# A change to a kernel

A Trainium2 kernel in Tile. Each change is traced through the code before it is run; then its result is given, and at the end why.

## The inputs

From the reference program:

~~~python
D_MODEL = 1024
BATCH = 1
SEQ = 256
DEPTH = 2
GRID_W = 64
CTX_LEN = 256
N_BRANCH = 4
BRANCH_W = 256
ML_HEADS = 4
ML_DH = 64
ML_CHUNK = 128
CONV_W = 3
DA_HEADS = 4
DA_DK = 32
DA_DV = 64
Q_BLOCK = 128
ROPE_BASE = 10000.0
FN_GROUPS = 4
FN_GD = 64
SG_GROUPS = 4
SG_GD = 64
SG_CHUNK = 128
D_FF = 2816
EPS = 1e-6
COL_SIZES = (2 * ML_HEADS * ML_DH, ML_HEADS * ML_DH, ML_HEADS * ML_DH, 4 * ML_HEADS,
             2 * DA_HEADS * DA_DK, 2 * DA_HEADS * DA_DK, DA_HEADS * DA_DV,
             FN_GROUPS * FN_GD, SG_GROUPS * SG_GD, SG_GROUPS * SG_GD, N_BRANCH * D_MODEL)
IN_WIDTH = sum(COL_SIZES)
kernel_name = 'hybrid_mlstm_diffattn_fnet_sgu_dit_trunk'
_first_inputs = setup_inputs
_narrow_inputs = setup_inputs
~~~

The reference program's inputs, by name, type and shape:

~~~text
x: float32 [1, 256, 1024]
c: float32 [1, 1024]
ctx: float32 [1, 256, 1024]
c_ctx: float32 [1024]
w_ada: float32 [2, 1024, 6144]
b_ada: float32 [2, 6144]
norm_g: float32 [2, 4, 1024]
w_in: float32 [2, 1024, 6672]
ml_conv_w: float32 [2, 3, 512]
ml_conv_b: float32 [2, 512]
ml_gate_b: float32 [2, 2, 2, 4]
ml_norm: float32 [2, 256]
da_lam: float32 [2, 4, 32]
da_subln: float32 [2, 64]
sg_norm: float32 [2, 256]
sg_w: float32 [2, 4, 128, 128]
sg_b: float32 [2, 4, 128]
w_branch: float32 [2, 4, 256, 1024]
w_out: float32 [2, 1024, 1024]
ffn_up: float32 [2, 1024, 5632]
ffn_conv_w: float32 [2, 3, 2816]
ffn_conv_b: float32 [2, 2816]
ffn_down: float32 [2, 2816, 1024]
~~~

## The kernel

This version passes the check below. Parts that the changes do not touch are left out, as marked.

~~~python
import math
from contextlib import ExitStack, contextmanager
import numpy as np
import concourse.bass as bass
import concourse.tile as tile
from concourse import mybir
from concourse._compat import with_exitstack
F32 = mybir.dt.float32
F32R = mybir.dt.float32r
I32 = mybir.dt.int32
AF = mybir.ActivationFunctionType
ALU = mybir.AluOpType
AX = mybir.AxisListType
PSUM = bass.MemoryType.PSUM
D = 1024
KD = 8
T = 512
FF = 2816
# ... lines 19 to 25 stand in the diff
V_G, V_BA, V_MW, V_MB, V_FW, V_FB, V_GB, V_END = 0, 32, 80, 92, 96, 162, 184, 185
B_ML, B_SG, B_SUB, B_LAM, B_END = 0, 256, 512, 576, 704
@with_exitstack
def trunk_kernel(ctx: ExitStack, tc: tile.TileContext, I, out):
    nc = tc.nc
    per = ctx.enter_context(tc.tile_pool(name="per", bufs=1))
    vp = ctx.enter_context(tc.tile_pool(name="vp", bufs=2))
    lp = ctx.enter_context(tc.tile_pool(name="lp", bufs=1))
    rawp = ctx.enter_context(tc.tile_pool(name="rawp", bufs=CFG["raw"]))
    hip = ctx.enter_context(tc.tile_pool(name="hip", bufs=CFG["hi"]))
    lop = ctx.enter_context(tc.tile_pool(name="lop", bufs=CFG["hi"]))
    hp = ctx.enter_context(tc.tile_pool(name="hp", bufs=1))
    tiny = ctx.enter_context(tc.tile_pool(name="tiny", bufs=4))
    wk = ctx.enter_context(tc.tile_pool(name="wk", bufs=2))
    mmp = ctx.enter_context(tc.tile_pool(name="mmp", bufs=CFG["mm"], space=PSUM))
    axp = ctx.enter_context(tc.tile_pool(name="axp", bufs=8 - CFG["mm"], space=PSUM))
    drp = ctx.enter_context(tc.tile_pool(name="drp", bufs=2, space=bass.MemoryType.DRAM))
    cst = per.tile([128, C_END], F32, name="cst")
    idr = per.tile([128, 36], F32R, name="idr")
    ident = cst[:, C_ID:C_ID + 128]
    onec = cst[:, C_ONE:C_ONE + 1]
    def aux(name="aux"):
        return axp.tile([128, 512], F32, tag="aux", name=name)
    def mmb(name="mm"):
        return mmp.tile([128, 512], F32, tag="mm", name=name)
    turn = [0.0, CFG["tb"]]
    todo = []
    sq = []
# ... lines 54 to 58 left out
    def open_ada(stack, side, ns):
        pool = stack.enter_context(tc.tile_pool(name="adap", bufs=1, side=side))
# ... lines 61 to 63 left out
    def init_ada(ad):
# ... lines 65 to 67 left out
        e = pool.tile([128, 1024], F32, name="ar", tag="ar", bufs=2)
        for st in range(ns):
            nc.scalar.activation(out=e, in_=scb[:, st, :], func=AF.Tanh, scale=0.5)
            nc.vector.scalar_tensor_tensor(out=scb[:, st, :], in0=e, scalar=1.0, in1=scb[:, st, :],
                                           op0=ALU.add, op1=ALU.mult)
    def tick(n=1, after=None):
        for _ in range(n):
            if todo:
                if after is None:
                    todo.pop(0)()
                else:
                    with tc.issue_after(after):
                        todo.pop(0)()
    def wload(src, n=1024):
        raw = rawp.tile([128, 1024], F32, tag="raw", name="raw")
        nc.sync.dma_start(out=raw[:, :n], in_=src)
        wn[0] += 1
        hpool, lpool = (hip, lop)
        if more and more_on and wn[0] % (CFG["hi"] + CFG["x1"]) >= CFG["hi"]:
            hpool, lpool = more
        hi = hpool.tile([128, 1024], F32R, tag="hi", name="hi")
        lo = lpool.tile([128, 1024], F32R, tag="lo", name="lo")
        with after(hold[0]):
            nc.scalar.copy(hi[:, :n], raw[:, :n])
# ... lines 92 to 96 left out
        e.tensor_tensor(out=lo[:, :n], in0=raw[:, :n], in1=hi[:, :n].bitcast(F32), op=ALU.subtract)
        return hi, lo
    def mm3(ps, a, b, start, stop):
        nc.tensor.matmul(ps, a[0], b[0], start=start, stop=False)
        nc.tensor.matmul(ps, a[0], b[1], start=False, stop=False)
        nc.tensor.matmul(ps, a[1], b[0], start=False, stop=stop)
    def gemm(ps, wt, act, c0, c1, ks=range(KD), w0=0, first=True, last=True):
        n = len(ks)
        for i, k in enumerate(ks):
            s = slice((w0 + i) * 128, (w0 + i + 1) * 128)
            mm3(ps, (wt[0][:, s], wt[1][:, s]), (act[k][0][:, c0:c1], act[k][1][:, c0:c1]),
                first and i == 0, last and i == n - 1)
# ... lines 109 to 111 left out
    def rsqrt(v, n, post=1.0):
        y = tiny.tile([128, 16], F32, tag="rs_y", name="rs_y")
# ... lines 114 to 136 left out
    def rstd_rows(st, n, spread=True):
        nt = n // 128
# ... lines 139 to 151 left out
        P["bv"] = lp.tile([128, B_END], F32, tag="bv", name="bv")
# ... lines 153 to 155 left out
    def ada_main(n, sct, pool):
        ps = aux("ada")
        for kh in range(2):
            raw = pool.tile([128, 1024], F32, tag="ada_w", name="ada_w", bufs=CFG["nst"])
            nc.sync.dma_start(out=raw, in_=I["w_ada"][n, kh])
            for j in range(4):
                at = nc.tensor.matmul(ps[32 * j:32 * j + 32, 0:256], sct[:, kh * 4 + j, :],
# ... lines 163 to 167 left out
    def ada_fin(n, sb, mod, vec):
        p2 = aux("ada2")
        for i in range(2):
            at = nc.tensor.matmul(p2[:, 2 * i:2 * i + 2], sb[:, i * 128:(i + 1) * 128], cst[:, C_SEL:C_SEL + 2],
# ... lines 172 to 177 left out
    def ada_row(ad, i, m, ns, mod, vec):
        pool, scb, junk = ad
        raw = pool.tile([128, 1024], F32, tag="ar", name="ar", bufs=2)
        nc.sync.dma_start(out=raw, in_=I["w_adaT"][i])
        for st in range(ns):
# ... lines 183 to 200 left out
    class Stat:
        def __init__(self, n, plan):
            self.n, self.plan, self.st, self.acc = n, plan, None, None
        def flush(self, last):
            first = self.st is None
# ... lines 206 to 211 left out
            t = wk.tile([128, 512], F32, tag="sq" if lone or p[k] != "n" else "acc", name="sq", bufs=2)
# ... lines 213 to 247 left out
        def take(self, m, ps, c0, c1, add=False, stat=False, i=0):
# ... lines 249 to 279 left out
    def x_to_tokens(pool):
        for t in range(2):
            xt.append(pool.tile([128, D], F32, name=f"xt{t}"))
# ... lines 283 to 288 left out
    def row_of(G, tag, scale):
        pt = aux("row")
# ... lines 291 to 311 left out
    class TokOut:
# ... lines 313 to 315 left out
        def mm(self, t, d, a, w, first, last):
# ... lines 317 to 321 left out
            jk = wk.tile([128, 512], F32, tag="sq", name="jk")
            nc.scalar.activation(out=jk, in_=self.acc[t][d], func=AF.Square, accum_out=self.ss[t][:, d:d + 1])
            y = wk.tile([128, 512], F32, tag="acc", name="yt")
# ... lines 325 to 350 left out
            jk = wk.tile([128, 512], F32, tag="sq", name="jk")
# ... lines 352 to 373 left out
    def start(stp):
# ... lines 375 to 387 left out
        ps = [mmb("f0"), mmb("f1")]
# ... lines 389 to 416 left out
        def shifted(i):
            ks = slice(2 * i, 2 * i + 2)
            nc.vector.tensor_copy(Bh[:, ks, :], mod[:, ks, :])
            nc.vector.tensor_tensor(out=Bl[:, ks, :], in0=mod[:, ks, :], in1=Bh[:, ks, :].bitcast(F32), op=ALU.subtract)
            for k in (2 * i, 2 * i + 1):
                for c0 in (0, 256):
                    s = c0 // 256
                    xk = x0[k][:, c0:c0 + 256]
                    nc.scalar.activation(out=h[k][0][:, c0:c0 + 256], in_=xk, func=AF.Identity, bias=mod[:, k, s:s + 1],
                                         scale=1.0)
# ... lines 427 to 445 left out
        nb = CFG["nb"]
        for j in range(7):
# ... lines 448 to 456 left out
            if j >= 3:
                if j >= 7 - nb:
                    bmain(j - 7 + nb)
                proj(j - 3)
        def bstep(i):
            bmain(nb + i)
            if i + nb <= 5:
                for q in range(4) if i + nb == 5 else []:
                    bproj(q)
            if i + nb == 5:
                bs = wk.tile([128, 512], F32, tag="t2", name="bs")[:, 0:256]
                nc.vector.tensor_scalar(out=bs[0:2, :], in0=pb[0][0:2, 0:256], scalar1=256.0, scalar2=None, op0=ALU.mult)
                pt = aux("bwt")
                for c in range(2):
                    nc.tensor.transpose(pt[:, 2 * c:2 * c + 2], bs[0:2, c * 128:(c + 1) * 128], ident[0:2, 0:2])
                nc.vector.tensor_copy(bw, pt[:, 0:4].rearrange("p (c s) -> p c s", c=2))
        return h, (ps, bstep, bw)
    def layer(l):
        last = l == 1
        Pl = P[l]
        vec, bv = Pl["vec"], Pl["bv"]
        load_layer2(l, Pl)
        lam_init = 0.8 - 0.6 * math.exp(-0.3 * l)
        TQ = 256 if last else 512
        NTQ = TQ // 128
        mod = mods[l]
        ns = 1 if last else 2
        i0 = 32 if last else -16
        if l == 1:
# ... lines 486 to 488 left out
            xtp = ctx.enter_context(tc.tile_pool(name="xtp", bufs=1, side="right"))
            for nm in ("hi2", "lo2"):
                more.append(ctx.enter_context(tc.tile_pool(name=nm, bufs=CFG["x1"], side="right")))
        with ExitStack() as es:
            es1 = ExitStack()
            zap = es.enter_context(tc.tile_pool(name="zap", bufs=1))
            es4 = ExitStack()
            if l == 0:
                h, pre = start(es4.enter_context(tc.tile_pool(name="stp", bufs=1)))
            brp = es1.enter_context(tc.tile_pool(name="brp", bufs=3, side="right"))
            za = [zap.tile([128, TQ], F32, name=f"za{m}", tag=f"za{m}") for m in range(KD)]
            z = []
            br = {}
            def new_br(g):
                br[g] = [(brp.tile([128, TQ], F32R, name=f"bh{k}", tag=f"bh{k}"),
                          brp.tile([128, TQ], F32R, name=f"bl{k}", tag=f"bl{k}")) for k in range(2)]
            def split_out(dst, src, scale=None):
                if scale is None:
                    nc.scalar.copy(dst[0], src)
                    nc.vector.tensor_tensor(out=dst[1], in0=src, in1=dst[0].bitcast(F32), op=ALU.subtract)
                else:
                    nc.scalar.activation(out=dst[0], in_=src, func=AF.Copy, scale=scale)
                    nc.vector.scalar_tensor_tensor(out=dst[1], in0=src, scalar=scale, in1=dst[0].bitcast(F32),
                                                   op0=ALU.mult, op1=ALU.subtract)
            def hot():
                return later(-CFG["hot"] if last else 0)
            def tm_proj(i, nt, take, wt=None):
                wt = wt or [wload(I["w_tm"][l, i, kh]) for kh in range(2)]
                for t2 in range(0, nt, 2):
                    ps = mmb()
                    for t in range(2):
                        c = (t2 + t) * 128
                        for k in range(KD):
                            w = wt[k // 4]
                            s = slice((k % 4) * 256, (k % 4 + 1) * 256)
                            mm3(ps[:, t * 256:(t + 1) * 256], (h[k][0][:, c:c + 128], h[k][1][:, c:c + 128]),
                                (w[0][:, s], w[1][:, s]), k == 0, k == KD - 1)
                    take(t2, ps.rearrange("p (t c) -> p t c", t=2))
            def finish_heads(g, hs, t2, wmul, wbc, post):
                sq = wk.tile([128, 512], F32, tag="t1", name="fsq")
                hv = hs[:, t2:t2 + 2, :].rearrange("p t (h d) -> p (t h) d", d=64)
                sv = sq.rearrange("p (a d) -> p a d", d=64)
                if CFG["fa"]:
                    nc.scalar.activation(out=sq.rearrange("p (t c) -> p t c", t=2), in_=hs[:, t2:t2 + 2, :], func=AF.Square)
                else:
                    nc.gpsimd.tensor_tensor(out=sv, in0=hv, in1=hv, op=ALU.mult)
                v = tiny.tile([128, 16], F32, tag="rs_v", name="rs_v")[:, :8]
                nc.vector.tensor_reduce(out=v, in_=sv, axis=AX.X, op=ALU.add)
                nc.vector.tensor_scalar(out=v, in0=v, scalar1=1.0 / 64, scalar2=EPS, op0=ALU.mult, op1=ALU.add)
                r = rsqrt(v, 8, post)
                nc.vector.tensor_tensor(out=sv, in0=hv, in1=r.rearrange("p (a o) -> p a o", o=1).to_broadcast([128, 8, 64]),
                                        op=ALU.mult)
                (nc.vector if CFG["fd"] else nc.gpsimd).tensor_tensor(out=wbc(sq), in0=wbc(sq), in1=wmul, op=ALU.mult)
                for k in range(2):
                    pt = aux("pt")
                    for t in range(2):
                        nc.tensor.transpose(pt[:, t * 128:(t + 1) * 128],
# ... lines 546 to 559 stand in the diff
                    gemm(ps[:, :TQ], wb, br[g], 0, TQ, ks=range(2), w0=2 * (m % 4))
                    o = za[m] if first else sig
                    at = nc.vector.scalar_tensor_tensor(out=o, in0=sig, scalar=1.0, in1=ps[:, :TQ], op0=ALU.add,
                                                        op1=ALU.mult)
                    if not first:
# ... lines 565 to 571 stand in the diff
                new_br(2)
                ft = w2.tile([128, 4, 256], F32, name="ft")
                dft = w2.tile([128, F_END], F32, name="dft")
                nc.sync.dma_start(out=dft, in_=I["dft"])
                def take_f(t2, ps):
                    with hot():
                        nc.scalar.copy(ft[:, t2:t2 + 2, :], ps)
                if pre is None:
                    fps = [mmb("f0")]
                    wt = [wload(I["w_tm"][l, 4, kh]) for kh in range(2)]
                    for k in range(KD):
                        for t in range(NTQ):
                            tm_k(fps[0], h, wt[k // 4], t, k)
                else:
                    fps, bstep, bw = pre
                    bstep(0)
                for i, ps in enumerate(fps):
                    take_f(2 * i, ps.rearrange("p (t c) -> p t c", t=2))
                ns_ = NTQ // 2
                PQ = []
                for k in range(2):
                    pq = w2.tile([128, ns_, 256], F32, name=f"PQ{k}")
                    ps = aux("f1").rearrange("p (s c) -> p s c", s=2)
                    for s in range(ns_):
# ... lines 596 to 598 left out
                        if pre is not None:
                            bstep(1 + 2 * k + s)
                    with hot():
                        nc.scalar.copy(pq, ps[:, 0:ns_, :])
                    PQ.append(pq)
                if pre is not None:
                    bstep(5)
                for k in range(2):
                    pq = PQ[k]
                    if pre is not None:
                        nc.vector.tensor_tensor(out=pq[:, :, 0:1], in0=pq[:, :, 0:1],
                                                in1=bw[:, k, :].rearrange("p (s o) -> p s o", o=1), op=ALU.add)
                    pl, pu = aux("f2"), aux("f3")
# ... lines 612 to 619 left out
                    with hot():
# ... lines 621 to 624 left out
            def mlstm():
                es2 = ExitStack()
                w2 = es2.enter_context(tc.tile_pool(name="w2", bufs=1, side="right"))
                new_br(0)
                Bt = w2.tile([128, T], F32, name="mlB", tag="mlB")
                NM = w2.tile([128, T], F32, name="mlNM")
                uem = w2.tile([128, 2, 4, 64], F32, name="uem")
                nc.gpsimd.memset(Bt, 0.0)
                nc.gpsimd.memset(NM, 0.0)
                Gt = w2.tile([128, 4, 2, 2, 32], F32, name="Gt", tag="mlU")
                nc.gpsimd.memset(Gt, 0.0)
                v1 = w2.tile([128, 4, 4, 65], F32, name="v1")
                nc.gpsimd.memset(v1[:, :, :, 64:65], 1.0)
                wt = [wload(I["w_v"][l, :, 816 * i:min(816 * i + 816, 2176)], min(816, 2176 - 816 * i)) for i in range(3)]
                for t in range(4):
                    ps = mmb("v")
                    c = t * 128
                    for k in range(KD):
                        w = wt[k // 3]
                        s = slice((k % 3) * 272, (k % 3 + 1) * 272)
                        mm3(ps[:, 0:272], (h[k][0][:, c:c + 128], h[k][1][:, c:c + 128]), (w[0][:, s], w[1][:, s]),
                            k == 0, k == KD - 1)
                    nc.vector.tensor_copy(Gt[:, t, :, :, 0:4], ps[:, 256:272].rearrange("p (a b c) -> p a b c", a=2, b=2))
                    nc.scalar.copy(v1[:, t, :, 0:64], ps[:, 0:256].rearrange("p (h d) -> p h d", d=64))
                ps = aux("pg")
                for t in range(4):
                    nc.tensor.transpose(ps[:, t * 128:(t + 1) * 128], Gt[:, t].rearrange("p a b c -> p (a b c)"), ident)
                U = w2.tile([128, T], F32, name="mlU", tag="mlU")
                G = wk.tile([128, 512], F32, tag="sq", name="mlG")
                nc.scalar.activation(out=G, in_=ps, func=AF.Identity, bias=vec[:, V_GB:V_GB + 1], scale=1.0)
                E1 = wk.tile([128, 512], F32, tag="t1", name="mlE")
                L1 = wk.tile([128, 512], F32, tag="t2", name="mlL")
                r = slice(64, 128)
                nc.vector.scalar_tensor_tensor(out=E1[r], in0=G[r], scalar=-1.0, in1=G[r], op0=ALU.mult, op1=ALU.min)
                nc.scalar.activation(out=E1[r], in_=E1[r], func=AF.Exp)
                nc.scalar.activation(out=E1[r], in_=E1[r], func=AF.Ln, bias=1.0, scale=1.0)
                nc.vector.scalar_tensor_tensor(out=L1[r], in0=G[r], scalar=0.0, in1=E1[r], op0=ALU.min, op1=ALU.subtract)
                def scans(dst, src, po, pi, d0, op0, op1, init):
                    for d in range(2):
# ... lines 664 to 671 left out
                        for q in range(2):
                            a = d0[i].to_broadcast([4, 256]) if d0 is not None else src[i, rng[q]]
# ... lines 674 to 676 left out
                L2 = wk.tile([128, 512], F32, tag="acc", name="mlL2", bufs=CFG["acc"])
# ... lines 678 to 683 left out
                EM = wk.tile([128, 512], F32, tag="t1", name="mlEM")
                nc.vector.tensor_tensor(out=EM[q], in0=NM[q], in1=Bt[q], op=ALU.subtract)
                nc.scalar.activation(out=EM[q], in_=EM[q], func=AF.Exp)
                pu = aux("pu")
                pv_ = pu.rearrange("p (a t c) -> p a t c", a=2, t=4)
                for a, src in enumerate((U, EM)):
# ... lines 690 to 694 left out
                NMr = [w2.tile([128, T], F32R, name=f"NMr{i}", tag=tg)[0:36] for i, tg in ((0, "mlB"), (1, "mlU"))]
                nc.vector.tensor_copy(NMr[0][:, :TQ], NM[q, :TQ])
                nc.vector.tensor_tensor(out=NMr[1][:, :TQ], in0=NM[q, :TQ], in1=NMr[0][:, :TQ].bitcast(F32), op=ALU.subtract)
                qk = []
                for j in range(4):
                    n = TQ if j < 2 else T
                    wt = wload(I["w_qk"][l, j])
                    ps = mmb("qk")
                    gemm(ps[:, :n], wt, h, 0, n)
                    w = lambda i: vec[:, V_MW + 4 * i + j:V_MW + 4 * i + j + 1]
                    a = w2.tile([128, n], F32, name=f"qk{j}")
                    nc.scalar.activation(out=a[:, :n], in_=ps[:, :n], func=AF.Identity, bias=vec[:, V_MB + j:V_MB + j + 1],
                                         scale=w(1))
# ... lines 708 to 713 left out
                    th = wk.tile([128, 512], F32, tag="sig", name="th")
                    nc.scalar.activation(out=th[:, :n], in_=a[:, :n], func=AF.Tanh, scale=0.5)
                    nc.vector.scalar_tensor_tensor(out=a[:, :n], in0=th[:, :n], scalar=1.0, in1=a[:, :n],
                                                   op0=ALU.add, op1=ALU.mult)
                    qk.append(a)
                wo = w2.tile([128, NTQ, 256], F32, name="wo")
                def take_o(t2, ps):
                    th = wk.tile([128, 512], F32, tag="t2", name="tho").rearrange("p (t c) -> p t c", t=2)
                    nc.scalar.activation(out=th, in_=ps, func=AF.Tanh, scale=0.5)
# ... lines 723 to 726 left out
                tm_proj(0, NTQ, take_o)
                hs = w2.tile([128, NTQ, 256], F32, name="hs")
                if last and CFG["xw"] == 0:
                    x_to_tokens(xtp)
                for hd in range(4):
                    kc, p0 = 2 + hd // 2, 64 * (hd % 2)
                    pr = slice(p0, p0 + 64)
                    Ws = []
                    for d in range(2):
                        row = hd + 32 * d
                        nb = aux("nb")
                        for i in range(2):
                            nc.tensor.matmul(nb[:, :TQ], idr[0:36, row:row + 1].to_broadcast([36, 128]), NMr[i][:, :TQ],
                                             start=(i == 0), stop=(i == 1))
                        W = w2.tile([128, 9 if last else 10, 128], F32, name="W", tag="W", bufs=CFG["W"])
                        mask = cst[:, C_MF:C_MF + 128] if d == 0 else cst[:, C_MB:C_MB + 128]
                        u = lambda j: uem[:, 0, j, row:row + 1]
                        for j in range(NTQ):
                            nc.vector.scalar_tensor_tensor(out=W[:, j, :], in0=nb[:, j * 128:(j + 1) * 128], scalar=u(j),
                                                           in1=mask, op0=ALU.add, op1=ALU.add)
                        nc.scalar.activation(out=W[:, 0:NTQ, :], in_=W[:, 0:NTQ, :], func=AF.Exp)
                        for j in (2, 3):
                            nc.scalar.activation(out=W[:, 2 * j:2 * j + 2, :].rearrange("p a b -> p (a b)"), in_=nb[:, 0:256],
                                                 func=AF.Exp, bias=u(j), scale=1.0)
                        sj, tj = (0, 1) if d == 0 else (1, 0)
                        nc.scalar.activation(out=W[:, 8, :], in_=nb[:, tj * 128:(tj + 1) * 128], func=AF.Exp, bias=u(sj), scale=1.0)
                        if not last:
                            nc.scalar.activation(out=W[:, 9, :], in_=nb[:, (2 + tj) * 128:(3 + tj) * 128], func=AF.Exp,
                                                 bias=u(2 + sj), scale=1.0)
# ... lines 756 to 761 stand in the diff
                    SL = aux("SL")
                    for j in range(2):
                        nc.tensor.matmul(SL[:, j * 256:(j + 1) * 256], kT[pr, j * 128:(j + 1) * 128], qT[pr, 0:256],
                                         start=True, stop=True)
                    SLv = SL.rearrange("p (b c) -> p b c", c=128)
                    for d in range(2):
                        mulw(d, 0, 2, SLv[:, 0:4:3, :])
                        mulw(d, 8, 9, SLv[:, 1 + d:2 + d, :])
                    for j in (2, 3):
                        SC = aux("SC")
                        nc.tensor.matmul(SC[:, :TQ], kT[pr, j * 128:(j + 1) * 128], qT[pr, 0:TQ], start=True, stop=True)
                        SCv = SC.rearrange("p (b c) -> p b c", c=128)
                        for d in range(2):
                            mulw(d, 2 * j, 2 * j + 2, SCv[:, 0:2, :])
                            if not last:
# ... lines 777 to 782 stand in the diff
                        nu = aux("nu")
                        nv = nu[:, 0:260].rearrange("p (t c) -> p t c", c=65)
                        sj, tj = (0, 1) if d == 0 else (1, 0)
                        for t in range(NTQ):
                            if t < 2:
                                terms = [(4 + t, 2), (6 + t, 3), (t, t)] + ([(8, sj)] if t == tj else [])
                            else:
                                terms = [(t, t)] + ([(9, 2 + sj)] if t == 2 + tj else [])
                            for i, (slot, s) in enumerate(terms):
                                nc.tensor.matmul(nv[:, t, :], W[:, slot, :], v1[:, s, hd, :], start=(i == 0),
                                                 stop=(i == len(terms) - 1))
                        de = tiny.tile([128, 4, 1], F32, tag="de", name="de")[:, 0:NTQ]
                        den = nv[:, 0:NTQ, 64:65]
                        em = uem[:, 1, 0:NTQ, row:row + 1]
                        nc.vector.tensor_copy(de, den)
                        nc.vector.scalar_tensor_tensor(out=de, in0=de, scalar=-1.0, in1=de, op0=ALU.mult, op1=ALU.max)
                        nc.vector.tensor_tensor(out=de, in0=de, in1=em, op=ALU.max)
                        nc.vector.reciprocal(out=de, in_=de)
                        hv = hs[:, 0:NTQ, hd * 64:(hd + 1) * 64]
                        if d == 0:
                            nc.vector.tensor_tensor(out=hv, in0=nv[:, 0:NTQ, 0:64], in1=de.to_broadcast([128, NTQ, 64]),
                                                    op=ALU.mult)
                        else:
                            tm = wk.tile([128, 512], F32, tag="t2", name="tm")[:, 0:NTQ * 64].rearrange(
                                "p (t c) -> p t c", c=64)
                            nc.vector.tensor_tensor(out=tm, in0=nv[:, 0:NTQ, 0:64], in1=de.to_broadcast([128, NTQ, 64]),
                                                    op=ALU.mult)
                            nc.gpsimd.tensor_tensor(out=hv, in0=hv, in1=tm, op=ALU.add)
                for t2 in range(0, NTQ, 2):
                    finish_heads(0, hs, t2, wo[:, t2:t2 + 2, :], lambda s: s.rearrange("p (t c) -> p t c", t=2), 0.5)
                es2.close()
            def diff_tiles():
                dp = es3.enter_context(tc.tile_pool(name="dp", bufs=1, side="right"))
                return ([dp.tile([128, nt, 256], F32, name=f"dqk{i}") for i, nt in ((0, NTQ), (1, 4))],
                        dp.tile([128, 4, 256], F32, name="dvt"))
            def diff(dqk, dvt):
                es2 = ExitStack()
                w2 = es2.enter_context(tc.tile_pool(name="w2", bufs=1, side="right"))
                new_br(1)
                lam = tiny.tile([128, 4], F32, tag="lam", name="lam")
                lt = wk.tile([128, 512], F32, tag="t2", name="lt")
# ... lines 824 to 826 left out
                nc.vector.tensor_reduce(out=lam[:, 0:2], in_=ltv, axis=AX.X, op=ALU.add)
                nc.scalar.activation(out=lam[:, 0:2], in_=lam[:, 0:2], func=AF.Exp)
                nc.vector.tensor_tensor(out=lam[:, 2:3], in0=lam[:, 1:2], in1=lam[:, 0:1], op=ALU.subtract)
                neglam = tiny.tile([128, 1], F32, tag="neglam", name="neglam")
                nc.vector.tensor_scalar(out=neglam, in0=lam[:, 2:3], scalar1=-lam_init, scalar2=None, op0=ALU.add)
                def take_rope(dst):
                    def f(t2, ps):
                        if t2 >= 2:
                            nc.scalar.copy(dst[:, t2:t2 + 2, :], ps)
                            return
                        for t in range(2):
                            sw = wk.tile([128, 512], F32, tag="t2", name="sw")[:, 0:256]
# ... lines 839 to 851 left out
                tm_proj(1, NTQ, take_rope(dqk[0]))
                tm_proj(2, 4, take_rope(dqk[1]))
                def take_dv(t2, ps):
                    nc.scalar.copy(dvt[:, t2:t2 + 2, :], ps)
                tm_proj(3, 4, take_dv)
                dh = w2.tile([128, 4, 256], F32, name="dh")
                sc = 32 ** -0.5
                def stacked(i, g, nt):
                    sl = w2.tile([128, nt, 4, 32], F32R, name=f"sl{i}", tag=f"sl{i}", bufs=2)
                    src = dqk[i][:, 0:nt, g * 32:(g + 1) * 32].rearrange("p t (o d) -> p t o d", o=1).to_broadcast(
                        [128, nt, 2, 32])
                    hi, lo = (sl[:, :, 0:4:3, :], sl[:, :, 1:3, :]) if i == 0 else (sl[:, :, 0:4:2, :], sl[:, :, 1:4:2, :])
                    nc.scalar.copy(hi, src)
                    nc.vector.tensor_tensor(out=lo, in0=src, in1=hi.bitcast(F32), op=ALU.subtract)
                    pt = aux("pt")
                    for t in range(nt):
                        nc.tensor.transpose(pt[:, t * 128:(t + 1) * 128],
                                            sl[:, t, :, :].rearrange("p a d -> p (a d)").bitcast(F32), ident)
                    o = w2.tile([128, nt * 128], F32R, name=f"st{i}", tag=f"st{i}", bufs=2)
                    if i == 0:
                        nc.scalar.copy(o, pt[:, :nt * 128])
# ... lines 873 to 917 stand in the diff
                                 lambda s: s.rearrange("p (a c) -> p a c", c=64), 1.0 - lam_init)
                es2.close()
            def sgu():
                es2 = ExitStack()
                w2 = es2.enter_context(tc.tile_pool(name="w2", bufs=1, side="right"))
                new_br(3)
                ug = []
                for j in range(2):
                    wt = wload(I["w_u"][l, j])
                    ps = mmb("u")
                    gemm(ps[:, :TQ], wt, h, 0, TQ)
                    a = w2.tile([128, T], F32, name=f"ug{j}")
                    with hot():
                        nc.scalar.activation(out=a[:, :TQ], in_=ps[:, :TQ], func=AF.Gelu_apprx_tanh)
                    ug.append(a)
                gv = w2.tile([128, 4, 256], F32, name="gv")
                sgw = w2.tile([128, 4, 128], F32, name="sgw")
                sgb = w2.tile([128, 2, 128], F32, name="sgb")
                nc.sync.dma_start(out=sgw, in_=I["sgw"][l])
                nc.sync.dma_start(out=sgb, in_=I["sgb"][l])
                sums = tiny.tile([128, 8], F32, tag="sums", name="sums")
                def take_sv(t2, ps):
                    for t in range(2):
                        with hot():
                            nc.scalar.activation(out=gv[:, t2 + t, :], in_=ps[:, t, :], func=AF.Gelu_apprx_tanh,
                                                 accum_out=sums[:, t2 + t:t2 + t + 1])
                tm_proj(5, NTQ, take_sv)
                mean = tiny.tile([128, 4], F32, tag="mean", name="mean")
                nc.vector.tensor_scalar(out=mean[:, :NTQ], in0=sums[:, :NTQ], scalar1=1.0 / 256, scalar2=None, op0=ALU.mult)
                for t in range(NTQ):
                    nc.vector.tensor_scalar(out=gv[:, t, :], in0=gv[:, t, :], scalar1=mean[:, t:t + 1], scalar2=None,
                                            op0=ALU.subtract)
                    sq = wk.tile([128, 512], F32, tag="sq", name="sq")
                    nc.scalar.activation(out=sq[:, :256], in_=gv[:, t, :], func=AF.Square, accum_out=sums[:, 4 + t:5 + t])
                v = tiny.tile([128, 16], F32, tag="rs_v", name="rs_v")[:, :NTQ]
                nc.vector.tensor_scalar(out=v, in0=sums[:, 4:4 + NTQ], scalar1=1.0 / 256, scalar2=EPS, op0=ALU.mult, op1=ALU.add)
                r = rsqrt(v, NTQ)
                for t in range(NTQ):
                    nc.vector.scalar_tensor_tensor(out=gv[:, t, :], in0=gv[:, t, :], scalar=r[:, t:t + 1],
                                                   in1=bv[:, B_SG:B_SG + 256], op0=ALU.mult, op1=ALU.mult)
                for k in range(2):
                    ps = aux("sg")
                    for t in range(NTQ):
# ... lines 961 to 964 left out
                    sp = wk.tile([128, 512], F32, tag="t1", name="sp")
                    nc.vector.tensor_tensor(
                        out=sp[:, :TQ].rearrange("p (t c) -> p t c", c=128),
                        in0=ps[:, :TQ].rearrange("p (t c) -> p t c", c=128),
                        in1=sgb[:, k:k + 1, :].to_broadcast([128, NTQ, 128]), op=ALU.add)
                    nc.vector.tensor_tensor(out=sp[:, :TQ], in0=sp[:, :TQ], in1=ug[k][:, :TQ], op=ALU.mult)
                    split_out(br[3][k], sp[:, :TQ])
                es2.close()
            def open_z():
                zp = es.enter_context(tc.tile_pool(name="zp", bufs=1))
                z.extend((zp.tile([128, TQ], F32R, name=f"zh{k}"), zp.tile([128, TQ], F32R, name=f"zl{k}"))
                         for k in range(KD))
            es3 = ExitStack()
            fourier()
            sgu()
# ... lines 980 to 987 stand in the diff
                todo.extend((lambda m=m: ada_row(ad, i0 + m, m, ns, mod, vec))
# ... lines 989 to 1000 stand in the diff
            A2 = mod_scale(vec, mod, 4, 2, True, ns)
            if l == 0:
                for c0 in (0, 256):
                    xp = (ctx if c0 == 0 else es_ctx).enter_context(tc.tile_pool(name=f"xp{c0}", bufs=1, side="right"))
                    x[c0] = [xp.tile([128, 256], F32, name=f"x{c0}_{k}") for k in range(KD)]
                    for k in range(KD):
                        nc.sync.dma_start(out=x[c0][k], in_=I["xT"][:, k, c0:c0 + 256])
            yn = None if last else YNorm(zap, TQ, "za")
            def out_gemm(parts, act, src, yn, ks, w0=0, n=1024, add=False, stat=False, lag=0, nt=0):
                kept = {}
                late = []
                for c0, c1 in parts:
                    ms = list(range(KD))
                    if kept:
                        ms = ms[::-1]
                    for i, m in enumerate(ms):
                        wt = kept.pop(m, None) or wload(src(m), n)
                        if c0 == 0 and len(parts) > 1 and m >= KD - CFG["keep"]:
                            kept[m] = wt
                        ps = mmb("o")
                        if c0 == 0 and i < lag:
                            gemm(ps[:, :c1 - c0], wt, act, c0, c1, ks=ks[:-1], last=False)
                            late.append((m, wt, ps, i))
                            if i < lag - 1:
                                continue
                        else:
                            gemm(ps[:, :c1 - c0], wt, act, c0, c1, ks=ks)
                            late.append((m, None, ps, i))
                        for m, wt, ps, j in late:
                            if wt is not None:
                                gemm(ps[:, :c1 - c0], wt, act, c0, c1, ks=ks[-1:], w0=len(ks) - 1, first=False)
                            yn.take(m, ps[:, :c1 - c0], c0, c1, add, stat, j)
                            tick(nt)
                        late = []
                    yield (c0, c1)
            parts = [(0, 256)] if last else [(0, 256), (256, 512)]
            h2 = new_h()
            if last:
                xap = es.enter_context(tc.tile_pool(name="xap", bufs=1))
                xa = [xap.tile([128, D], F32, name=f"xa{t}") for t in range(2)]
                to = TokOut(g1)
                ws = {}
                for k in range(KD):
                    ws[k] = wload(I["w_or"][k])
                    if k == CFG["ka"]:
                        arow = row_of(A2, "sig", 1.0)
                    if k < KD - CFG["kh"]:
                        for t in range(2):
                            for d in range(2):
                                to.mm(t, d, z[k], ws[k], k == 0, False)
                hb = {}
                h1 = lambda t: lambda: tok_h1(t, xa, arow, hb)
                re = lambda t: lambda: to.residual(t)
                def late():
                    with later(-CFG["ph"]):
                        to.residual(1)
                        tok_h1(1, xa, arow, hb)
                to.finish(z, ws, KD - CFG["kh"], KD, {(0, 0): [], (0, 1): [re(0)], (1, 0): [h1(0)], (1, 1): [late]},
                          nc.gpsimd if CFG["yp"] & 1 else None)
                if CFG["ev"]:
                    for k in range(KD):
                        for t in range(2):
                            tok_h2(t, k, h2, mod[:, 24:32], hb)
                else:
                    for t in range(2):
                        for k in range(KD):
                            tok_h2(t, k, h2, mod[:, 24:32], hb)
            for c0, c1 in [] if last else out_gemm(parts, z, lambda m: I["w_out"][l, m], yn, range(KD), stat=True):
                with later(CFG["p1"] if c0 else 0):
                    yn.add_to_x(c0, c1, G1)
                    make_h(h2, c0, c1, A2, mod, 24, CFG["g2"] if last else CFG["g1"])
# ... lines 1072 to 1074 left out
        with ExitStack() as es:
            yp = es.enter_context(tc.tile_pool(name="yp", bufs=1))
            ap = es.enter_context(tc.tile_pool(name="ap", bufs=2))
            fp = es.enter_context(tc.tile_pool(name="fp", bufs=10))
            yn = None if last else YNorm(yp, TQ)
            def up(i, wa, wg, c0, c1, f, mix=False):
# ... lines 1081 to 1083 left out
                if mix:
                    for k in range(KD):
                        for p, w in ((pa, wa), (pg, wg)):
                            gemm(p[:, :n], w, h2, c0, c1, ks=[k], w0=k, first=k == 0, last=k == KD - 1)
# ... lines 1088 to 1092 left out
                nc.scalar.activation(out=a[:, :n], in_=pa[:, :n], func=AF.Identity, bias=vec[:, V_FB + i:V_FB + i + 1],
                                     scale=w(1))
# ... lines 1095 to 1115 left out
            def ups(i0, i1):
                for i in range(i0, i1):
# ... lines 1118 to 1120 left out
                    w2 = [wload(I["w_up"][l, i, q]) for q in range(2)]
                    hold[:] = [None, False]
                    at = up(i, w2[0], w2[1], 0, TQ, f[i], last and i == 0 and CFG["mix"])
# ... lines 1124 to 1129 left out
            if not last:
# ... lines 1131 to 1134 left out
                for c0, c1 in parts:
                    for j in range(nu) if c0 == 0 else range(nu - 1, -1, -1):
                        w2 = kept.pop(j, None) or [wload(I["w_up"][l, j, q]) for q in range(2)]
# ... lines 1138 to 1141 left out
            if last:
                ws = {}
                n1 = KF - CFG["kt"]
                to = TokOut(None)
# ... lines 1146 to 1160 left out
            for s, (a, b) in enumerate([] if last else SEGS):
                ups(nu, min(b + 1, KF))
                nu = min(b + 1, KF)
                nk = b - a
# ... lines 1165 to 1222 left out
def ins_of(i):
    return i.ins if hasattr(i, "ins") else i
# ... lines 1225 to 1281 left out
def kernel(**inputs):
# ... lines 1283 to 1286 left out
    I = {n: nc.dram_tensor(n, v.shape, mybir.dt.from_np(v.dtype), kind="ExternalInput").ap() for n, v in arrays.items()}
# ... lines 1288 to 1292 left out
~~~

## The check

Each version is built for the chip and then run in the instruction-level simulator with its race detector on. The run must end, and the outputs must be finite and agree with the reference within bounds. A version can fail by a data race, a semaphore race, a deadlock, NaN or inf, wrong values, a read of memory that it has not written, or a refusal by the build. The simulator fills memory that was never written with NaN and refuses most reads of bytes that still belong to an earlier tile. Tile gives a tile its slot at its first write; tiles of one tag take their slots in the order in which the code first writes them, while other ready work may be reordered; a deadlock over slots is found when the kernel is built. The race detector takes semaphore waits and drains, with what follows from them, as order. Queue order serves between TensorE's matmuls and transposes, except in the row-tile case below; on another engine it does not order a compute instruction's write after an earlier compute instruction's read, whatever the distance. It also counts as data races, when nothing orders them, two engines on one PSUM bank and 32-partition quadrant, reads included; two matmuls from different row tiles of one tiling mode into one bank and quadrant; and two Pool instructions in which different Q7 cores both read or both write the same 16 partitions, the cores being counted from each operand's start partition. A wait on an engine's compute instruction covers its earlier compute instructions. Most reads of SBUF or PSUM bytes last written under another tensor's name are refused, padding included.

## Change 1, to the kernel above

~~~diff
--- before.py
+++ after.py
@@ -19,7 +19,7 @@
 KF = 22
 EPS = 1e-6
 SEGS = ((0, 6), (6, 14), (14, 22))
-CFG = dict(hi=4, raw=4, tb=0.6, tw=0.8, tw1=1.0, x1=2, mm=3, paddk=8, tk=4, acc=2, xw=0, hd=1, hq=3, na=48, tu=3, to=1, ka=2, yp=0, ph=400, xq=0, ev=0, kh=4, kt=4, ld=2, fa=1, fd=1, dl=2, W=2, h0=3, mix=1, mix0=0, keep=4, hot=400, p1=0, p2=0, lag=4, rj=1, nst=5, nb=4, fw=(0, 2), g0="nddddddd", g1="nddddddn", g2="nnnnnnnn", g3="nnnnnnnn", te=0.65)
+CFG = dict(hi=4, raw=4, tb=0.6, tw=0.8, tw1=1.0, x1=2, mm=3, paddk=8, tk=4, acc=2, xw=0, m2=0, f0=(1, 1), f1=(1, 2), f2=(1, 2), n0=(1, 1), n1=(1, 1), hd=1, hq=3, na=48, tu=3, to=1, ka=2, yp=0, ph=400, xq=0, ev=0, kh=4, kt=4, ld=2, fa=1, fd=1, dl=2, W=2, h0=3, mix=1, mix0=0, keep=4, hot=400, p1=0, p2=0, lag=4, rj=1, nst=5, nb=4, fw=(0, 2), g0="nddddddd", g1="nddddddn", g2="nnnnnnnn", g3="nnnnnnnn", te=0.65)
 C_ID, C_MF, C_MB, C_RC, C_RS, C_SEL, C_ONE, C_END = 0, 128, 256, 384, 448, 512, 514, 515
 F_DFT, F_CD, F_SD, F_ND, F_END = 0, 512, 640, 768, 896
 RS = -27.0 / 32
@@ -546,14 +546,17 @@
                                             sq[:, t * 256 + k * 128:t * 256 + (k + 1) * 128], ident)
                     c = t2 * 128
                     split_out((br[g][k][0][:, c:c + 256], br[g][k][1][:, c:c + 256]), pt[:, 0:256])
-            def merge(g, first=False, final=False, ticks=(1,)):
+            def merge(g, first=False, final=False):
                 wb = None
                 for m in range(KD):
                     wt = wload(I["w_gate"][l, m, g])
                     if m % 4 == 0:
                         wb = wload(I["w_branch"][l, g, m // 4])
                     ps = mmb("gt")
-                    gemm(ps[:, :TQ], wt, h, 0, TQ)
+                    gemm(ps[:, :TQ], wt, h, 0, TQ, ks=range(4), last=False)
+                    if not final:
+                        yield
+                    gemm(ps[:, :TQ], wt, h, 0, TQ, ks=range(4, KD), w0=4, first=False)
                     sig = wk.tile([128, 512], F32, tag="sig", name="sig")[:, :TQ]
                     nc.scalar.activation(out=sig, in_=ps[:, :TQ], func=AF.Tanh, scale=0.5)
                     ps = mmb("yb")
@@ -565,7 +568,15 @@
                         (nc.vector if final else nc.gpsimd).tensor_tensor(out=za[m], in0=za[m], in1=sig, op=ALU.add)
                     if final:
                         split_out(z[m], za[m], 0.5)
-                    tick(ticks[m % len(ticks)], ins_of(at))
+                    tick(1, ins_of(at))
+                    yield
+            units = []
+            def fill(n):
+                for _ in range(n):
+                    while units:
+                        if next(units[0], 0) is None:
+                            break
+                        units.pop(0)
             def fourier():
                 es2 = ExitStack()
                 w2 = es2.enter_context(tc.tile_pool(name="w2", bufs=1, side="right"))
@@ -756,6 +767,7 @@
                         Ws.append(W)
                     qT = qk[hd // 2]
                     kT = qk[kc]
+                    fill(CFG["n0"][l])
                     def mulw(d, a, b, s):
                         nc.vector.scalar_tensor_tensor(out=Ws[d][:, a:b, :], in0=s, scalar=0.03125, in1=Ws[d][:, a:b, :],
                                                        op0=ALU.mult, op1=ALU.mult)
@@ -777,6 +789,7 @@
                                 mulw(d, j, j + 1, SCv[:, j:j + 1, :])
                                 if j == 2 + d:
                                     mulw(d, 9, 10, SCv[:, 3 - d:4 - d, :])
+                    fill(CFG["n1"][l])
                     for d in range(2):
                         row = hd + 32 * d
                         W = Ws[d]
@@ -873,45 +886,65 @@
                     else:
                         nc.vector.tensor_copy(o, pt[:, :nt * 128])
                     return o
-                for hd in range(4):
-                    qs = [stacked(0, 2 * hd + c, NTQ) for c in range(2)]
-                    ks = [stacked(1, 2 * hd + c, 4) for c in range(2)]
-                    o = aux("do")
-                    for t in range(NTQ):
-                        k0, k1 = (0, 512) if t < 2 else (256, 512)
-                        nk = k1 - k0
-                        nm = tiny.tile([128, 2], F32, tag="nm", name="nm")
-                        sm = tiny.tile([128, 2], F32, tag="sm", name="sm")
-                        pss, Es = [], []
-                        for c in range(2):
-                            ps = aux("ds")
-                            nc.tensor.matmul(ps[:, :nk], qs[c][:, t * 128:(t + 1) * 128], ks[c][:, k0:k1],
-                                             start=True, stop=True)
-                            nc.vector.tensor_reduce(out=nm[:, c:c + 1], in_=ps[:, :nk], axis=AX.X, op=ALU.max, negate=True)
-                            pss.append(ps)
-                        nc.vector.tensor_scalar(out=nm, in0=nm, scalar1=sc, scalar2=None, op0=ALU.mult)
-                        for c in range(2):
-                            E = w2.tile([128, 512], F32, name="E", tag="E", bufs=3)
-                            nc.scalar.activation(out=E[:, :nk], in_=pss[c][:, :nk], func=AF.Exp, bias=nm[:, c:c + 1], scale=sc,
-                                                 accum_out=sm[:, c:c + 1])
-                            Es.append(E)
-                        nc.vector.reciprocal(out=sm, in_=sm)
-                        nc.vector.tensor_tensor(out=sm[:, 1:2], in0=sm[:, 1:2], in1=neglam, op=ALU.mult)
-                        nc.vector.tensor_scalar(out=Es[0][:, :nk], in0=Es[0][:, :nk], scalar1=sm[:, 0:1], scalar2=None,
-                                                op0=ALU.mult)
-                        nc.vector.scalar_tensor_tensor(out=Es[0][:, :nk], in0=Es[1][:, :nk], scalar=sm[:, 1:2],
-                                                       in1=Es[0][:, :nk], op0=ALU.mult, op1=ALU.add)
-                        pt = aux("pt")
-                        for b in range(nk // 128):
-                            nc.tensor.transpose(pt[:, b * 128:(b + 1) * 128], Es[0][:, b * 128:(b + 1) * 128], ident)
-                        aT = wk.tile([128, 512], F32, name="aT", tag="sq")
-                        nc.scalar.copy(aT[:, :nk], pt[:, :nk])
-                        for b in range(nk // 128):
-                            nc.tensor.matmul(o[:, t * 64:(t + 1) * 64], aT[:, b * 128:(b + 1) * 128],
-                                             dvt[:, k0 // 128 + b, hd * 64:(hd + 1) * 64], start=(b == 0),
-                                             stop=(b == nk // 128 - 1))
-                    nc.vector.tensor_copy(dh[:, 0:NTQ, hd * 64:(hd + 1) * 64],
-                                          o[:, 0:NTQ * 64].rearrange("p (t c) -> p t c", c=64))
+                st, ot = {}, {}
+                def stacks(hd):
+                    st[hd] = [[stacked(i, 2 * hd + c, nt) for c in range(2)] for i, nt in ((0, NTQ), (1, 4))]
+                def soft(hd, t):
+                    qs, ks = st[hd]
+                    k0, k1 = (0, 512) if t < 2 else (256, 512)
+                    nk = k1 - k0
+                    nm = tiny.tile([128, 2], F32, tag="nm", name="nm")
+                    sm = tiny.tile([128, 2], F32, tag="sm", name="sm")
+                    pss, Es = [], []
+                    for c in range(2):
+                        ps = aux("ds")
+                        nc.tensor.matmul(ps[:, :nk], qs[c][:, t * 128:(t + 1) * 128], ks[c][:, k0:k1],
+                                         start=True, stop=True)
+                        nc.vector.tensor_reduce(out=nm[:, c:c + 1], in_=ps[:, :nk], axis=AX.X, op=ALU.max, negate=True)
+                        pss.append(ps)
+                    nc.vector.tensor_scalar(out=nm, in0=nm, scalar1=sc, scalar2=None, op0=ALU.mult)
+                    for c in range(2):
+                        E = w2.tile([128, 512], F32, name="E", tag="E", bufs=3)
+                        nc.scalar.activation(out=E[:, :nk], in_=pss[c][:, :nk], func=AF.Exp, bias=nm[:, c:c + 1], scale=sc,
+                                             accum_out=sm[:, c:c + 1])
+                        Es.append(E)
+                    nc.vector.reciprocal(out=sm, in_=sm)
+                    nc.vector.tensor_tensor(out=sm[:, 1:2], in0=sm[:, 1:2], in1=neglam, op=ALU.mult)
+                    nc.vector.tensor_scalar(out=Es[0][:, :nk], in0=Es[0][:, :nk], scalar1=sm[:, 0:1], scalar2=None,
+                                            op0=ALU.mult)
+                    nc.vector.scalar_tensor_tensor(out=Es[0][:, :nk], in0=Es[1][:, :nk], scalar=sm[:, 1:2],
+                                                   in1=Es[0][:, :nk], op0=ALU.mult, op1=ALU.add)
+                    return Es[0], k0 // 128, nk // 128
+                def turned(E, b0, n):
+                    pt = aux("pt")
+                    for b in range(n):
+                        nc.tensor.transpose(pt[:, b * 128:(b + 1) * 128], E[:, b * 128:(b + 1) * 128], ident)
+                    aT = wk.tile([128, 512], F32, name="aT", tag="sq")
+                    nc.scalar.copy(aT[:, :n * 128], pt[:, :n * 128])
+                    return aT
+                def attend(hd, t, aT, b0, n):
+                    if t == 0:
+                        ot[hd] = aux("do")
+                    o = ot[hd]
+                    for b in range(n):
+                        nc.tensor.matmul(o[:, t * 64:(t + 1) * 64], aT[:, b * 128:(b + 1) * 128],
+                                         dvt[:, b0 + b, hd * 64:(hd + 1) * 64], start=(b == 0), stop=(b == n - 1))
+                    if t == NTQ - 1:
+                        nc.vector.tensor_copy(dh[:, 0:NTQ, hd * 64:(hd + 1) * 64],
+                                              o[:, 0:NTQ * 64].rearrange("p (t c) -> p t c", c=64))
+                steps = [(hd, t) for hd in range(4) for t in range(NTQ)]
+                stacks(0)
+                cur = soft(*steps[0])
+                for i, (hd, t) in enumerate(steps):
+                    if t == NTQ - 1 and hd < 3:
+                        stacks(hd + 1)
+                        fill(CFG["f0"][l])
+                    nxt = soft(*steps[i + 1]) if i + 1 < len(steps) else None
+                    fill(CFG["f1"][l])
+                    aT = turned(*cur)
+                    fill(CFG["f2"][l])
+                    attend(hd, t, aT, *cur[1:])
+                    cur = nxt
                 for t2 in range(0, NTQ, 2):
                     finish_heads(1, dh, t2,
                                  bv[:, B_SUB:B_SUB + 64].rearrange("p (o c) -> p o c", o=1).to_broadcast([128, 8, 64]),
@@ -980,8 +1013,9 @@
             if last:
                 more_on.append(1)
             dqk = diff_tiles()
+            units.extend([merge(2, True), merge(3)])
             mlstm()
-            merge(2, first=True)
+            units.append(merge(0))
             if not last or CFG["na"] < 40:
                 ad = open_ada(es, "left", ns)
                 init_ada(ad)
@@ -989,12 +1023,12 @@
                             for m in range(CFG["na"] if last else 16, 40))
             diff(*dqk)
             es3.close()
-            merge(3)
-            merge(0)
+            fill(64)
             G1 = mod_scale(vec, mod, 2, 1, False, ns)
             g1 = row_of(G1, "t1", RS) if last else None
             open_z()
-            merge(1, final=True)
+            units.append(merge(1, final=True))
+            fill(64)
             turn[1] = CFG["tw1"] if last else CFG["tw"]
             es1.close()
             tick(len(todo))
~~~

### Trace

1. The hunks in order.
- CFG gains `m2`, `f0=(1,1)`, `f1=(1,2)`, `f2=(1,2)`, `n0=(1,1)`, `n1=(1,1)`. Pool sizes stay: `hi=4`, `raw=4`, `mm=3`, aux 8−3=5 banks.
- `merge` becomes a generator: the "gt" gemm is split into `ks=range(4)` and `range(4, KD)` with a yield between; a second yield ends each m. Tags "mm", "hi", "lo", "sig", tiles `za`, `br[g]`.
- `units` and `fill(n)` advance the generators.
- `mlstm` calls `fill` twice per head.
- `diff` is split into `stacks`, `soft`, `turned`, `attend` and pipelined. Tags st0, st1, E, nm, sm, sq, aux.
- The merges 2, 3, 0 are queued and interleaved; `fill(64)` drains them.

2. `fill`. A bare `yield` gives None, so the loop breaks; exhaustion gives 0 and pops the unit. A non-final merge has 16 yields. `mlstm` consumes 4×2=8: merge(2) m=0..3. In `diff`, l=0: 16 steps×2+3=35; l=1: 8×4+3=35. Total 43 of 48; `fill(64)` runs the last 5. All units end before `open_z`.

3. Split gemm. First half: `first=True, last=False`, weights `w0+i`=0..3. Second: `w0=4`, i=0..3 gives columns 512..1023 with k=4..7, `first=False`. Indices match the old single call. Does another start clear this bank's bits in between? The Trainium skill, "PSUM — Partial Sum Buffer", states that a first matmul clears bits over its own bank only. The "gt" tile stays live and owns its bank; the matmuls in between go to aux tiles. Accumulation holds. Inside the head loop and the steps loop no `mmb` is called, so the open "gt" plus "yb" need at most 2 of 3 slots.

4. Order on `za`. merge(2, first) writes all `za[m]` before merge(3) adds, since `units[0]` is drained first. merge(0) is appended after `mlstm()` and runs after merge(3), so `br[0]` is written by then. The sum order 2, 3, 0, 1 is unchanged.

5. Slots of `brp` (bufs=3, tags bh/bl). Creation order: br2, br3, br0, br1. br1 is first written in the `finish_heads(1, ...)` after the steps loop and needs br2's slot. merge(2) finished 8 fills into the loop. The slot is free, closed by step 2's count.

6. Weight slots. `wb` is loaded at `m % 4 == 0` and last read at m=3 or m=7. In `mlstm` the 8 fills cover m=0..3 exactly: the eighth fill emits the "yb" gemm of m=3 and stops at the end yield. So no `wb` or `wt` is held when `tm_proj(1..3)` in `diff` calls `wload`. The next fill comes inside the steps loop, where only merges load weights. Within a merge: wt0, wb, wt1, wt2, wt3 against 4 slots; wt0 is dead before wt1, as in the old code. No cycle over "hi"/"lo". With `more_on` in l=1 the ring only widens.

7. `tick` now runs inside `mlstm` (4 times) and `diff`. `todo` is extended only after `mlstm`; what it holds earlier is in left-out lines and is not judged. During `diff`, `ada_row` uses tag "ar" and parts left out. `ada_row` writes `mod`; total ticks after the extend: 4+8+8+8=28, then `tick(len(todo))`. Before the change: 24 ticks. `G1 = mod_scale(vec, mod, 2, ...)` now follows 20 ticks rather than 16, so no fewer rows are written before it.

8. Tag "sig" (wk, bufs=2): each `sig` is written and last read within one fill. In `mlstm`, `th` is dead before the head loop. No overlap.

9. Tags st0, st1 (bufs=2). `stacks(hd)` makes two tiles of each tag, filling both slots. Loop for l=0, hd=0: i=0 emits soft(0,1), i=1 soft(0,2), i=2 soft(0,3). At i=3, `t == NTQ-1`, `stacks(1)` runs; soft(0,3), the last reader of `st[0]`, was emitted at i=2. For l=1: i=0 emits soft(0,1), i=1 calls `stacks(1)`. The old tiles have no later reader, so the slots free without a cycle. hd=3 skips `stacks`; `nxt` is None at the last step.

10. Tag "E" (bufs=3). Call soft(s) writes A_s (`Es[0]`) and B_s (`Es[1]`). Program order: A0, B0, A1, B1, turned(A0), A2, B2, turned(A1). At the write of B1: A0 is live (read by `turned` later), B0 is dead after the `scalar_tensor_tensor`, A1 is live. With a free pool, B1 takes B0's slot: three live tiles, three slots. At A2: A1 live, B1 and A0 dead. At B2: A1, A2, B2. The peak is exactly 3.

11. Suspicion on step 10: if B1 were bound to the slot of the tile three back, A0, would it deadlock? B1's `activation` on ScalarE would wait for the transposes of A0. Those need A0, finished by soft(0), and an aux slot for `pt`. They do not depend on B1's data. On TensorE the "ds" matmuls of soft(1) precede them and need only aux slots. The fill between may emit "gt" and "yb" matmuls on weights that `wload` copies on ScalarE, but the transposes need none of them, and other ready work may be reordered; `sig` (ScalarE Tanh) is read by VectorE, not TensorE. The "mm" slot of the latest "gt" waits on that Tanh, yet two other slots exist. In l=1, f1=2 emits gt, then yb: slots held are at most the new gt and yb plus an older one whose readers precede B1. The transposes get through, so even this reading resolves.

12. Tag "aux" (5 banks). Live at `turned(cur)`: `o`, `pt`, and the two "ds" of `nxt` until their Exp. That is 4. At `stacks(hd+1)`: `o` plus `pt` tiles one after another, each freed by its copy. `ot[hd]` is first written in `attend(hd,0)`, after `attend(hd-1, NTQ-1)` copied the old one out. If a tick takes an aux tile, the count is 5, and the "ds" tiles free once Exp runs. Aux tiles are first written in code order, and `o` is the only long-lived one; with slots drawn from the free pool the other four rotate, as the old loop needed with `o` held across 3×4=12 later aux tiles. That old loop also shows that slots are not bound round-robin, which settles step 10 in favour of the free pool.

13. `o` groups: each t starts at `b == 0`, which clears the bank's bits but not data; earlier columns are complete by then. The groups never interleave. `k0 // 128` and `nk // 128` give (0,4) or (2,2), passed as `cur[1:]`; `dvt[:, b0+b]` stays within 0..3.

14. nm, sm (bufs=4) die inside `soft`. `aT` (tag "sq", bufs=2) lives across the f2 fill; merge's printed lines use no "sq". `junk` for `ada_row` comes from `ad`.

15. Space: no new tiles or pools, pool opening order unchanged; `brp`, `zap` and `h` outlive all fills. `za` is merely written earlier, in its own pool.

16. Hazards: the GpSimd add `za[m] += sig` and VectorE writes are tracked tile dependencies; each PSUM tile has its own bank. The in-between matmuls of other tiling modes target other banks.

17. Weighing. No certain fault appears. The riskiest new access is the write of `Es[1]` in `soft(*steps[i + 1])` while the previous `Es[0]` is still live; `bufs=3` covers the peak of three. The residual risk is a slot deadlock from reordering or from left-out tick work. The forecast is a pass.

Verdict before the run: it passes the check (chance of passing: 77 in 100).

### Result

The version passed the check.

## Why change 1 passed

A near version deadlocked:

~~~text
DeadlockException: Deadlock detected!
Tile bv_5087 (needed by I-8402, InstDMACopy from kernel.py::155) is waiting for a slot of tag 'bv' (without tag= or offset=, a tile's tag is its name) of pool 'lp' (bufs=1); all of that tag's slots are held by bv_94.
Tile st0_2340 (needed by I-2341, InstTensorCopy from kernel.py::885) is waiting for a slot of tag 'st0' (without tag= or offset=, a tile's tag is its name) of pool 'w2' (bufs=2); all of that tag's slots are held by st0_2283, st0_2293.
[cut]
~~~

From that version to this one:

~~~diff
--- before.py
+++ after.py
@@ -20,5 +20,5 @@
 EPS = 1e-6
 SEGS = ((0, 6), (6, 14), (14, 22))
-CFG = dict(hi=4, raw=4, tb=0.6, tw=0.8, tw1=1.0, x1=2, mm=3, paddk=8, tk=4, acc=2, xw=0, m2=0, f0=0, f1=1, f2=1, n0=1, n1=1, hd=1, hq=3, na=48, tu=3, to=1, ka=2, yp=0, ph=400, xq=0, ev=0, kh=4, kt=4, ld=2, fa=1, fd=1, dl=2, W=2, h0=3, mix=1, mix0=0, keep=4, hot=400, p1=0, p2=0, lag=4, rj=1, nst=5, nb=4, fw=(0, 2), g0="nddddddd", g1="nddddddn", g2="nnnnnnnn", g3="nnnnnnnn", te=0.65)
+CFG = dict(hi=4, raw=4, tb=0.6, tw=0.8, tw1=1.0, x1=2, mm=3, paddk=8, tk=4, acc=2, xw=0, m2=0, f0=(1, 1), f1=(1, 2), f2=(1, 2), n0=(1, 1), n1=(1, 1), hd=1, hq=3, na=48, tu=3, to=1, ka=2, yp=0, ph=400, xq=0, ev=0, kh=4, kt=4, ld=2, fa=1, fd=1, dl=2, W=2, h0=3, mix=1, mix0=0, keep=4, hot=400, p1=0, p2=0, lag=4, rj=1, nst=5, nb=4, fw=(0, 2), g0="nddddddd", g1="nddddddn", g2="nnnnnnnn", g3="nnnnnnnn", te=0.65)
 C_ID, C_MF, C_MB, C_RC, C_RS, C_SEL, C_ONE, C_END = 0, 128, 256, 384, 448, 512, 514, 515
 F_DFT, F_CD, F_SD, F_ND, F_END = 0, 512, 640, 768, 896
@@ -768,5 +768,5 @@
                     qT = qk[hd // 2]
                     kT = qk[kc]
-                    fill(CFG["n0"])
+                    fill(CFG["n0"][l])
                     def mulw(d, a, b, s):
                         nc.vector.scalar_tensor_tensor(out=Ws[d][:, a:b, :], in0=s, scalar=0.03125, in1=Ws[d][:, a:b, :],
@@ -790,5 +790,5 @@
                                 if j == 2 + d:
                                     mulw(d, 9, 10, SCv[:, 3 - d:4 - d, :])
-                    fill(CFG["n1"])
+                    fill(CFG["n1"][l])
                     for d in range(2):
                         row = hd + 32 * d
@@ -937,11 +937,11 @@
                 cur = soft(*steps[0])
                 for i, (hd, t) in enumerate(steps):
-                    if t == 0 and hd < 3:
+                    if t == NTQ - 1 and hd < 3:
                         stacks(hd + 1)
-                    fill(CFG["f0"])
+                        fill(CFG["f0"][l])
                     nxt = soft(*steps[i + 1]) if i + 1 < len(steps) else None
-                    fill(CFG["f1"])
+                    fill(CFG["f1"][l])
                     aT = turned(*cur)
-                    fill(CFG["f2"])
+                    fill(CFG["f2"][l])
                     attend(hd, t, aT, *cur[1:])
                     cur = nxt
~~~

The pass rests on `if t == NTQ - 1 and hd < 3:` before `stacks(hd + 1)`. Each `stacks` call makes two `st0` and two `st1` tiles, and each tag has `bufs=2`, so one head fills every slot. `soft` runs one step ahead, so `soft(hd, NTQ-1)`, the last reader of `st[hd]`, is emitted at `t == NTQ - 2`. The next head's tiles therefore wait only on earlier code.

The near version called `stacks(hd + 1)` at `t == 0`. The message shows `st0_2340` waiting while `st0_2283` and `st0_2293` hold both slots. Their readers, the "ds" matmuls of the later `soft` calls, stand after the new `stacks`.

The message is cut, so the rest of the cycle is likely this: the four `pt` tiles of `stacks` cannot be copied out and hold four of the five aux banks. `soft` needs two "ds" banks at once, because both Exp calls read `nm` after both reductions. `bv_5087` likely waits only as a consequence.

The rule comes from the message and the code: when all of its tag's slots are held, a tile gets no slot until a holder's last access, a read or a write, has run. That deadlock was found at build, so no program existed. This version on a chip: not run.

The trace in hindsight. Step 9 decided it, though step 17 named `Es[1]` as the riskiest access rather than `st0`/`st1`.

Step 11, "f1=2 emits gt, then yb": this holds at i=0, 3, 4 only. Each `f0` fill flips the parity, so at i=1, 2, 5, 6, 7 an open "gt" is finished, "yb" follows, then a new "gt" opens.

Step 12, "held across 3×4=12 later aux tiles": the old `o` took its slot at its first write, after the three aux tiles of t=0, so 9.

Steps 7 and 14 rested on left-out `todo` and `ada_row` lines. The pass settles the doubts on slot deadlock and tick work for this build.

To carry over. When a loop is software-pipelined and one iteration's tiles fill all `bufs` of a tag, find the last access to the old tiles, a read or a write, in code order and check that it is emitted before the first write of the next set. Count also the PSUM tiles that stay held while that write waits.
